# A change to a kernel

A Trainium2 kernel in Tile. Each change is traced through the code before it is run; then its result is given, and at the end why.

## The reference

~~~python
import math
import jax, jax.numpy as jnp
from jax import lax
import numpy as np
D_MODEL = 1024
BATCH = 1
SEQ = 1024
DEPTH = 2
N_A_LAYERS = DEPTH // 2
N_B_LAYERS = DEPTH - N_A_LAYERS
GLA_HEADS = 4
GLA_DK = D_MODEL // 2
GLA_DV = D_MODEL
GLA_HK = GLA_DK // GLA_HEADS
GLA_HV = GLA_DV // GLA_HEADS
GLA_GATE_RANK = 16
GLA_GATE_NORM = 16.0
GLA_CHUNK = 64
DIFF_HEADS = 8
DIFF_HD = D_MODEL // (2 * DIFF_HEADS)
DIFF_VD = 2 * DIFF_HD
DIFF_QK = DIFF_HEADS * 2 * DIFF_HD
DIFF_V = DIFF_HEADS * DIFF_VD
Q_BLOCK = 128
ROPE_THETA = 10000.0
D_FF = 2816
CONV_WIDTH = 3
EPS = 1e-6
kernel_name = 'yoco_gla_diffattn_convffn'
def rmsnorm(x, w):
    xf = x.astype(jnp.float32)
    y = xf * lax.rsqrt(jnp.mean(xf * xf, axis=-1, keepdims=True) + EPS)
    return (y * w.astype(jnp.float32)).astype(x.dtype)
def rope_tables(seq):
    pos = jnp.arange(seq, dtype=jnp.float32)
    inv = ROPE_THETA ** (-jnp.arange(0, DIFF_HD, 2, dtype=jnp.float32) / DIFF_HD)
    f = pos[:, None] * inv[None, :]
    emb = jnp.concatenate([f, f], axis=-1)
    return jnp.cos(emb), jnp.sin(emb)
def apply_rope(x, cos, sin):
    c = cos[None, :, None, None, :]
    s = sin[None, :, None, None, :]
    x1, x2 = jnp.split(x, 2, axis=-1)
    rot = jnp.concatenate([-x2, x1], axis=-1)
    return (x.astype(jnp.float32) * c + rot.astype(jnp.float32) * s).astype(x.dtype)
def gla_mix(h, w_qkvg, w_gk1, w_gk2, b_gk, onorm_w, w_o):
    B, S, _ = h.shape
    C = GLA_CHUNK
    N = S // C
    proj = h @ w_qkvg
    q, k, v, g = jnp.split(proj, [GLA_DK, 2 * GLA_DK, 2 * GLA_DK + GLA_DV], axis=-1)
    gk = jax.nn.log_sigmoid(((h @ w_gk1) @ w_gk2 + b_gk).astype(jnp.float32)) / GLA_GATE_NORM
    def heads_k(t):
        return t.astype(jnp.float32).reshape(B, N, C, GLA_HEADS, GLA_HK).transpose(0, 3, 1, 2, 4)
    q = heads_k(q) * (GLA_HK ** -0.5)
    k = heads_k(k)
    gk = heads_k(gk)
    v = v.astype(jnp.float32).reshape(B, N, C, GLA_HEADS, GLA_HV).transpose(0, 3, 1, 2, 4)
    b = jnp.cumsum(gk, axis=3)
    b_last = b[:, :, :, -1:, :]
    q_in = q * jnp.exp(b)
    k_in = k * jnp.exp(-b)
    k_end = k * jnp.exp(b_last - b)
    causal = jnp.tril(jnp.ones((C, C), dtype=bool))
    scores = jnp.einsum('bhncd,bhnjd->bhncj', q_in, k_in)
    scores = jnp.where(causal, scores, 0.0)
    o_intra = jnp.einsum('bhncj,bhnje->bhnce', scores, v)
    contrib = jnp.einsum('bhncd,bhnce->bhnde', k_end, v)
    decay = jnp.exp(b_last[:, :, :, 0, :])
    def step(state, inp):
        d, c = inp
        return d[..., None] * state + c, state
    init = jnp.zeros((B, GLA_HEADS, GLA_HK, GLA_HV), jnp.float32)
    _, s_prev = lax.scan(step, init, (jnp.moveaxis(decay, 2, 0), jnp.moveaxis(contrib, 2, 0)))
    s_prev = jnp.moveaxis(s_prev, 0, 2)
    o_inter = jnp.einsum('bhncd,bhnde->bhnce', q_in, s_prev)
    o = (o_intra + o_inter).transpose(0, 2, 3, 1, 4).reshape(B, S, GLA_HEADS, GLA_HV)
    o = rmsnorm(o.astype(h.dtype), onorm_w).reshape(B, S, GLA_DV)
    o = o * jax.nn.silu(g)
    return o @ w_o
def shared_kv(h, kv_norm_w, w_kv, cos, sin):
    B, S, _ = h.shape
    kv = rmsnorm(h, kv_norm_w) @ w_kv
    k, v = jnp.split(kv, [DIFF_QK], axis=-1)
    k = apply_rope(k.reshape(B, S, DIFF_HEADS, 2, DIFF_HD), cos, sin)
    v = v.reshape(B, S, DIFF_HEADS, DIFF_VD)
    return k, v
def diff_attn(h, k_sh, v_sh, w_q, lam_p, subln_w, w_o, lam_init, cos, sin):
    B, S, _ = h.shape
    q = apply_rope((h @ w_q).reshape(B, S, DIFF_HEADS, 2, DIFF_HD), cos, sin)
    lp = lam_p.astype(jnp.float32)
    lam = jnp.exp(jnp.sum(lp[0] * lp[1])) - jnp.exp(jnp.sum(lp[2] * lp[3])) + lam_init
    nqb = S // Q_BLOCK
    qb = jnp.moveaxis(q.reshape(B, nqb, Q_BLOCK, DIFF_HEADS, 2, DIFF_HD), 1, 0)
    kpos = jnp.arange(S)
    scale = DIFF_HD ** -0.5
    def block(args):
        qblk, i = args
        s = jnp.einsum('bqhcd,bkhcd->bhcqk', qblk, k_sh).astype(jnp.float32) * scale
        qpos = i * Q_BLOCK + jnp.arange(Q_BLOCK)
        mask = kpos[None, :] <= qpos[:, None]
        s = jnp.where(mask[None, None, None], s, -jnp.inf)
        p = jax.nn.softmax(s, axis=-1)
        a = p[:, :, 0] - lam * p[:, :, 1]
        return jnp.einsum('bhqk,bkhe->bqhe', a.astype(v_sh.dtype), v_sh)
    o = lax.map(block, (qb, jnp.arange(nqb)))
    o = jnp.moveaxis(o, 0, 1).reshape(B, S, DIFF_HEADS, DIFF_VD)
    o = rmsnorm(o, subln_w) * (1.0 - lam_init)
    return o.reshape(B, S, DIFF_V) @ w_o
def conv_ffn(h, w_in, conv_w, conv_b, w_out):
    S = h.shape[1]
    u = h @ w_in
    up = jnp.pad(u, ((0, 0), (CONV_WIDTH - 1, 0), (0, 0)))
    c = sum(up[:, j:j + S, :] * conv_w[j] for j in range(CONV_WIDTH)) + conv_b
    a, g = jnp.split(c, 2, axis=-1)
    return (jax.nn.silu(g) * a) @ w_out
def setup_inputs(seed: int = 0) -> dict:
    key = jax.random.key(seed)
    ks = jax.random.split(key, 24)
    def nrm(k, shape, scale):
        return jax.random.normal(k, shape, jnp.float32) * scale
    def gain(k, shape):
        return 1.0 + 0.02 * jax.random.normal(k, shape, jnp.float32)
    D = D_MODEL
    return {
        'x': nrm(ks[0], (BATCH, SEQ, D), 1.0),
        'attn_norm_w': gain(ks[1], (DEPTH, D)),
        'ffn_norm_w': gain(ks[2], (DEPTH, D)),
        'gla_w_qkvg': nrm(ks[3], (N_A_LAYERS, D, 2 * GLA_DK + 2 * GLA_DV), D ** -0.5),
        'gla_w_gk1': nrm(ks[4], (N_A_LAYERS, D, GLA_GATE_RANK), D ** -0.5),
        'gla_w_gk2': nrm(ks[5], (N_A_LAYERS, GLA_GATE_RANK, GLA_DK), GLA_GATE_RANK ** -0.5),
        'gla_b_gk': nrm(ks[6], (N_A_LAYERS, GLA_DK), 0.1),
        'gla_onorm_w': gain(ks[7], (N_A_LAYERS, GLA_HV)),
        'gla_w_o': nrm(ks[8], (N_A_LAYERS, GLA_DV, D), GLA_DV ** -0.5),
        'kv_norm_w': gain(ks[9], (D,)),
        'w_kv': nrm(ks[10], (D, DIFF_QK + DIFF_V), D ** -0.5),
        'diff_w_q': nrm(ks[11], (N_B_LAYERS, D, DIFF_QK), D ** -0.5),
        'diff_lambda': nrm(ks[12], (N_B_LAYERS, 4, DIFF_HD), 0.1),
        'diff_subln_w': gain(ks[13], (N_B_LAYERS, DIFF_VD)),
        'diff_w_o': nrm(ks[14], (N_B_LAYERS, DIFF_V, D), DIFF_V ** -0.5),
        'ffn_w_in': nrm(ks[15], (DEPTH, D, 2 * D_FF), D ** -0.5),
        'ffn_conv_w': nrm(ks[16], (DEPTH, CONV_WIDTH, 2 * D_FF), CONV_WIDTH ** -0.5),
        'ffn_conv_b': nrm(ks[17], (DEPTH, 2 * D_FF), 0.02),
        'ffn_w_out': nrm(ks[18], (DEPTH, D_FF, D), D_FF ** -0.5),
        'final_norm_w': gain(ks[19], (D,)),
    }
def reference(x, attn_norm_w, ffn_norm_w, gla_w_qkvg, gla_w_gk1, gla_w_gk2, gla_b_gk, gla_onorm_w, gla_w_o,
              kv_norm_w, w_kv, diff_w_q, diff_lambda, diff_subln_w, diff_w_o,
              ffn_w_in, ffn_conv_w, ffn_conv_b, ffn_w_out, final_norm_w):
    S = x.shape[1]
    cos, sin = rope_tables(S)
    h = x
    k_sh = None
    v_sh = None
    for l in range(DEPTH):
        if l == N_A_LAYERS:
            k_sh, v_sh = shared_kv(h, kv_norm_w, w_kv, cos, sin)
        a_in = rmsnorm(h, attn_norm_w[l])
        if l < N_A_LAYERS:
            h = h + gla_mix(a_in, gla_w_qkvg[l], gla_w_gk1[l], gla_w_gk2[l], gla_b_gk[l], gla_onorm_w[l], gla_w_o[l])
        else:
            j = l - N_A_LAYERS
            lam_init = 0.8 - 0.6 * math.exp(-0.3 * l)
            h = h + diff_attn(a_in, k_sh, v_sh, diff_w_q[j], diff_lambda[j], diff_subln_w[j], diff_w_o[j], lam_init, cos, sin)
        h = h + conv_ffn(rmsnorm(h, ffn_norm_w[l]), ffn_w_in[l], ffn_conv_w[l], ffn_conv_b[l], ffn_w_out[l])
    return rmsnorm(h, final_norm_w)
_drawn_inputs = setup_inputs
def setup_inputs(seed=0):
    import zlib
    import numpy as np
    out = dict(_drawn_inputs(seed))
    spreads = {}
    factors = {'ffn_norm_w': 2.716,
     'gla_onorm_w': 3.798,
     'kv_norm_w': 3.954,
     'diff_subln_w': 5.78,
     'final_norm_w': 2.83}
    for name, (base, spread) in spreads.items():
        noise = np.random.default_rng([zlib.crc32(name.encode()), seed]).standard_normal(out[name].shape)
        drawn = base * np.exp(spread * noise) if base else spread * noise
        out[name] = __import__('jax').numpy.asarray(drawn.astype(out[name].dtype))
    for name, factor in factors.items():
        out[name] = (out[name] * factor).astype(out[name].dtype)
    return out
~~~

## The kernel

This version passes the check below. Parts that the changes do not touch are left out, as marked.

~~~python
import math
from collections import deque
from contextlib import ExitStack
import concourse.bass as bass
import concourse.tile as tile
from concourse import mybir
from concourse._compat import with_exitstack
F32 = mybir.dt.float32
F32R = mybir.dt.float32r
BF16 = mybir.dt.bfloat16
AF = mybir.ActivationFunctionType
ALU = mybir.AluOpType
AX = mybir.AxisListType
P = 128
S = 1024
D = 1024
ND = D // P
NB = S // P
HALF = 512
EPS = 1e-6
GH, GK, GV, GR = 4, 128, 256, 16
AH, HD, VD = 8, 64, 128
DFF = 2816
NF = DFF // P
NSLOT = 44
T256 = 7
WIN = 4
LASTF = 3
VGP = 4
OGP = 4
LAM_INIT = 0.8 - 0.6 * math.exp(-0.3 * 1)
NEG = -3.0e38
# ... lines 33 to 59 left out
):
    nc = tc.nc
    PE, ACT, DVE, POOL = nc.tensor, nc.scalar, nc.vector, nc.gpsimd
    const = ctx.enter_context(tc.tile_pool(name="const", bufs=1))
    up = ctx.enter_context(tc.tile_pool(name="up", bufs=NSLOT))
    sm = ctx.enter_context(tc.tile_pool(name="sm", bufs=3))
    pp = ctx.enter_context(tc.tile_pool(name="pp", bufs=8, space=bass.MemoryType.PSUM))
    dram = ctx.enter_context(tc.tile_pool(name="dram", bufs=1, space=bass.MemoryType.DRAM))
    count = [0]
    def uid(s):
        count[0] += 1
        return f"{s}_{count[0]}"
    def U(name, dt=F32):
        return up.tile([P, 1026], dt, tag="u", name=uid(name))[:, 0:1024]
    def rawtile(name):
        return up.tile([P, 1024], F32, tag="raw", name=uid(name), bufs=4)
    def PS(name):
        return pp.tile([P, 512], F32, tag="p", name=uid(name))
    def H(hf):
        return slice(hf * HALF, (hf + 1) * HALF)
    def tt(eng, o, a, b, op):
        eng.tensor_tensor(out=o, in0=a, in1=b, op=op)
    def stt(eng, o, a, s, b, op0, op1):
        eng.scalar_tensor_tensor(out=o, in0=a, scalar=s, in1=b, op0=op0, op1=op1)
    def lo_of(eng, lo, x, hi, scale=1.0):
        stt(eng, lo, x, scale, hi.bitcast(F32), ALU.mult, ALU.subtract)
    ctx.enter_context(tc.manual_schedule(engines={PE.engine, ACT.engine, nc.sync.engine}))
    ACT.preload_act_table_set("natural_log_exp_and_others")
    gains_sb = const.tile([P, 6, ND], F32, name="gains_sb")
    nc.sync.dma_start(gains_sb, gains.rearrange("p (g d) -> p g d", g=6))
    ones = const.tile([P, P], F32, name="ones")
    POOL.memset(ones, 1.0)
    nhalf = const.tile([P, NB], F32, name="nhalf")
    POOL.memset(nhalf, -0.5)
    def gain(g, d):
        return gains_sb[:, g, d:d + 1]
# ... lines 96 to 103 left out
    def plan_ffn(l):
        for i in range(NF):
            plan.append((w_in[l, i], w_in[l, NF + i], "pair"))
    plan_ffn(0)
    def plan_v(c):
        for j in range(4):
            plan.append((w_v[c * 4 + j], (G_KV, 2 * j, 2)))
# ... lines 111 to 120 left out
    LOADS, AHEAD, WENG = 3, 2, DVE
    def emit_load():
        src, *g = plan[nxt[0]]
        nxt[0] += 1
        raw = rawtile("raw")
        nc.sync.dma_start(raw, src)
        if g[-1] == "pair":
            raw = raw, rawtile("raw")
            nc.sync.dma_start(raw[1], g[0])
        loaded.append((raw, g[-1]))
# ... lines 131 to 156 left out
    def halves(x, name, eng=None):
        t = U(name, F32R)
        ACT.activation(t[:, H(0)], x, AF.Copy)
        if eng is POOL:
            tt(POOL, t[:, H(1)], x, t[:, H(0)].bitcast(F32), ALU.subtract)
        else:
            lo_of(DVE, t[:, H(1)], x, t[:, H(0)])
        return t
# ... lines 165 to 183 left out
    def emit_piece():
        ready.append(next(pair[0]))
    def prefetch(n, eng=None):
        while len(ready) < n and (pair or loaded or nxt[0] < len(plan)):
            emit_split(eng)
        while nxt[0] < len(plan) and (not loaded if plan[nxt[0]][-1] == "pair" else
                                      len(loaded) + len(ready) < max(n, LOADS)):
            emit_load()
    def take():
        prefetch(1)
        r = ready.popleft()
        prefetch(AHEAD)
        return r
    def proj_half(w, X, hf, ps=None, ks=range(ND)):
        wh, wl = (t.rearrange("p (k n) -> p k n", k=ND) for t in w)
        o = PS("pf") if ps is None else ps
        for k in ks:
            xh, xl = X[k]
            PE.matmul(o, wh[:, k], xh[:, H(hf)], start=(k == 0), stop=False)
            PE.matmul(o, wl[:, k], xh[:, H(hf)], start=False, stop=False)
            PE.matmul(o, wh[:, k], xl[:, H(hf)], start=False, stop=(k == ND - 1))
        return o
    def proj_F(w, X):
        return [proj_half(w, X, hf) for hf in range(2)]
    def rsqrt_small(y, ssq_ps, n, width, eps=None):
        m = sm.tile([P, NB], F32, tag="rs_m", name=uid("rs_m"))[:, 0:width]
        t = sm.tile([P, NB], F32, tag="rs_t", name=uid("rs_t"))[:, 0:width]
        y0 = sm.tile([P, NB], F32, tag="rs_y", name=uid("rs_y"))[:, 0:width]
# ... lines 212 to 220 left out
    def bcast_rows(col8, hf):
        ps = PS("rb")
        for b in range(4):
            c = col8[:, 4 * hf + b:4 * hf + b + 1]
            PE.matmul(ps[:, b * P:(b + 1) * P], c.broadcast_to([P, P]), ident, start=True, stop=True)
        return ps
    def split(x, scale=1.0, eng=DVE):
        xh = U("xh", F32R)
        xl = U("xl", F32R)
        ACT.activation(xh, x, AF.Copy, scale=scale)
        if eng is POOL:
            tt(POOL, xl, x, xh.bitcast(F32), ALU.subtract)
        else:
            lo_of(DVE, xl, x, xh, scale)
        return xh, xl
    class Norm:
        pool_adds = ND - 1
        def __init__(self, g=None, want_split=True):
            self.X, self.n, self.g, self.want = [], 0, g, want_split
        def add(self, x):
            d = self.n
            self.n += 1
            if self.want:
                self.X.append(split(x, scale=1.0 if self.g is None else gain(self.g, d)))
            if d == 0:
                self.acc = U("ssq")
                ACT.activation(self.acc, x, AF.Square)
            else:
                sq = U("sq")
                ACT.activation(sq, x, AF.Square)
                tt(POOL if d < self.pool_adds else DVE, self.acc, self.acc, sq, ALU.add)
        def finish1(self):
            st = PS("st")
            for b in range(NB):
                PE.matmul(st[:, b:b + 1], self.acc[:, b * P:(b + 1) * P], ones[:, 0:1], start=True, stop=True)
            self.rtok = sm.tile([P, NB], F32, tag="rtok", name=uid("rtok"), bufs=2)
            rsqrt_small(self.rtok, st[:, 0:NB], D, NB)
        def finish2(self):
            self.rbc = U("rbc")
            for hf in range(2):
                DVE.tensor_copy(self.rbc[:, H(hf)], bcast_rows(self.rtok, hf))
    class Wide(Norm):
        pool_adds = ND // 2
        def __init__(self, g, hs):
            super().__init__(g, False)
            self.hs, self.xs, self.f = hs, [], {q: [] for q in ("11", "21", "22", "t1", "t2", "t3", "t4")}
# ... lines 267 to 290 left out
    class Late:
        def __init__(self, g=None):
            self.g, self.X, self.begun = g, [None] * ND, set()
            self.acc = U("ssq")
            self.rtok = sm.tile([P, NB], F32, tag="rtok", name=uid("rtok"), bufs=2)
            self.rbc = U("rbc")
# ... lines 297 to 313 left out
        def finish1(self, hf):
            st = PS("st")
            for b in range(4):
                c = hf * HALF + b * P
                PE.matmul(st[:, b:b + 1], self.acc[:, c:c + P], ones[:, 0:1], start=True, stop=True)
            rsqrt_small(self.rtok[:, 4 * hf:4 * hf + 4], st[:, 0:4], D, 4)
        def finish2(self, hf):
            DVE.tensor_copy(self.rbc[:, H(hf)], bcast_rows(self.rtok, hf))
            if self.g is None:
                return
            for d in range(ND):
                o = self.X[d][:, H(hf)]
                tt(POOL if d % 3 == 2 else DVE, o, o, self.rbc[:, H(hf)], ALU.mult)
                nc.sync.dma_start(out[d][:, H(hf)], o)
    hs = [[dram.tile([P, S], F32, name=f"hs{l}_{d}") for d in range(ND)] for l in range(2)]
    td = [[dram.tile([P, 7, 2, HALF], F32, name=f"td{l}_{j}") for j in range((NF // 2 + 1) // 2)] for l in range(2)]
# ... lines 330 to 336 left out
    X = nm.X
    tps = proj_F(take(), X)
    ident = const.tile([P, P], F32, name="ident")
# ... lines 340 to 345 left out
    bgk_sb = const.tile([P, GH], F32, name="bgk_sb")
# ... lines 347 to 351 left out
    def blocks(t):
        return t.rearrange("p (b t) -> p b t", t=P)
    class Decay:
        def __init__(self, hd):
            self.hd = hd
        def gate(self):
            bias = bgk_sb[:, self.hd:self.hd + 1]
            ab = U("ab")
            self.mn = U("mn")
            for hf in range(2):
                gp = PS("gp")
                PE.matmul(gp, g2h[:, self.hd * P:(self.hd + 1) * P], T[:, H(hf)], start=True, stop=True)
                ACT.activation(ab[:, H(hf)], gp, AF.Abs, bias=bias)
                DVE.tensor_scalar(out=self.mn[:, H(hf)], in0=gp, scalar1=bias, scalar2=0.0, op0=ALU.add, op1=ALU.min)
            ACT.activation(ab, ab, AF.Exp, scale=-1.0)
            ACT.activation(ab, ab, AF.Ln, bias=1.0)
            tt(POOL, self.mn, self.mn, ab, ALU.subtract)
        def scan(self):
            b = self.b = U("b")
            for n in range(NB):
                tk = slice(n * P, (n + 1) * P)
                DVE.tensor_tensor_scan(out=b[:, tk], data0=ones, data1=self.mn[:, tk], initial=0.0,
                                       op0=ALU.mult, op1=ALU.add)
            self.dm = U("dm")
            tt(POOL, blocks(self.dm), blocks(b), blocks(b)[:, :, 63:64].broadcast_to([P, NB, P]), ALU.subtract)
        def exps(self):
            self.ep = U("ep")
            ACT.activation(self.ep, self.dm, AF.Exp, scale=inv)
            ACT.activation(self.dm, self.dm, AF.Exp, scale=-inv)
            ACT.activation(self.b, self.b, AF.Exp, scale=inv)
            self.dec = sm.tile([P, NB], F32, tag="dec", name=uid("dec"), bufs=2)
            DVE.tensor_copy(self.dec, blocks(self.b)[:, :, P - 1])
    class Head:
        def __init__(self, hd):
            self.hd = hd
            self.V = [U("v"), U("v")]
            self.W = [U("wg"), U("wg")]
            self.og, self.a, self.ssq = {}, {}, {}
            self.st = None
        def q(self, hf):
            if hf == 0:
                self.w = take()
                self.qps = []
            self.qps.append(proj_half(self.w, X, hf))
        def q_out(self):
            self.qr = U("qr")
            for hf in range(2):
                tt(DVE, self.qr[:, H(hf)], self.qps[hf], nm.rbc[:, H(hf)], ALU.mult)
        def k(self, hf):
            if hf == 0:
                self.w = take()
                self.kps = []
            else:
                prefetch(VGP)
            self.kps.append(proj_half(self.w, X, hf))
        def k_out(self):
            self.km = U("kr")
            for hf in range(2):
                tt(DVE, self.km[:, H(hf)], self.kps[hf], nm.rbc[:, H(hf)], ALU.mult)
            del self.kps, self.qps, self.w
        def decayed(self, dk):
            self.dec = dk.dec
            tt(DVE, self.km, self.km, dk.dm, ALU.mult)
            self.qm = U("qm")
            stt(DVE, self.qm, self.qr, qscale, dk.ep, ALU.mult, ALU.mult)
            self.ke = U("ke")
            tt(POOL, blocks(self.ke), blocks(self.km), blocks(dk.ep)[:, :, P - 1:P].broadcast_to([P, NB, P]), ALU.mult)
            stt(DVE, self.qr, self.qr, qscale, dk.b, ALU.mult, ALU.mult)
            self.qi = self.qr
        def vg(self, n):
# ... lines 422 to 439 left out
            sg = sm.tile([P, GV], F32, tag="t256", name=uid("sg"), bufs=T256)
# ... lines 441 to 445 left out
        def scores(self, n):
# ... lines 447 to 451 left out
            sc = sm.tile([P, P], F32, tag="t128", name=uid("sc"), bufs=5)
# ... lines 453 to 456 left out
            if n < NB - 1:
                ket = sm.tile([P, P], F32, tag="t128", name=uid("ket"), bufs=5)
                DVE.tensor_copy(ket, wk[:, P:2 * P])
            self.a[n] = sc, ket, wk
        def outputs(self, n):
# ... lines 462 to 473 left out
            if n < NB - 1:
                s = sm.tile([P, GV], F32, tag="t256", name=uid("state"), bufs=T256)
                if n == 0:
                    DVE.tensor_copy(s, wk[:, 2 * P:4 * P])
                else:
                    stt(DVE, s, self.st, self.dec[:, n:n + 1], wk[:, 2 * P:4 * P], ALU.mult, ALU.add)
                self.st = s
            if i == 0:
                self.ssq[j] = sm.tile([P, NB], F32, tag="ossq", name=uid("ossq"), bufs=2)
            junk = sm.tile([P, GV], F32, tag="t256", name=uid("junk"), bufs=T256)
            ACT.activation(junk, o, AF.Square, accum_out=self.ssq[j][:, i:i + 1])
            w = self.W[j][:, i * GV:(i + 1) * GV]
            tt(DVE, w, o, w, ALU.mult)
        def norm(self, j):
            ro = sm.tile([P, NB], F32, tag="ro", name=uid("ro"), bufs=2)
            rsqrt_small(ro[:, 0:4], self.ssq[j][:, 0:4], GV, 4)
            for i in range(4):
                w = self.W[j][:, i * GV:(i + 1) * GV]
                ACT.activation(w, w, AF.Copy, scale=ro[:, i:i + 1])
        def turn(self, j):
            og = self.og[j] = U("og")
            for e in range(2):
                tp = PS("tp")
                for i in range(4):
                    PE.transpose(tp[:, i * P:(i + 1) * P], self.W[j][:, i * GV + e * P:i * GV + (e + 1) * P], ident)
                DVE.tensor_copy(og[:, H(e)], tp)
    od = [dram.tile([P, 2, S], F32, name=f"od{i}") for i in range(GH - 1)]
    def spill(hd, head, j):
        if hd < GH - 1:
            nc.sync.dma_start(od[hd][:, :, H(j)], head.og.pop(j).rearrange("p (e t) -> p e t", e=2))
    decs = [Decay(hd) for hd in range(GH)]
    hds = [None] * GH
    def begin(hd):
        hds[hd] = Head(hd)
    side = {}
    def after(hd, u, f, *a):
        side.setdefault(12 * hd + u, []).append((f, a))
    def gate_rank():
        tf = U("tf")
        for hf in range(2):
            tt(DVE, tf[:, H(hf)], tps[hf], nm.rbc[:, H(hf)], ALU.mult)
        ACT.activation(T, tf, AF.Copy)
        lo_of(DVE, T[32:64], tf[32:64], T[32:64])
    T = U("T", F32R)
    after(0, 1, nm.finish1)
    after(0, 3, nm.finish2)
    after(0, 3, gate_rank)
    for f, u in ((lambda: hds[0].q_out(), 3), (lambda: hds[0].k_out(), 3), (decs[0].gate, 4), (decs[0].scan, 5),
                 (decs[0].exps, 6), (lambda: hds[0].decayed(decs[0]), 6)):
        after(0, u, f)
    for hd in range(GH):
        lag = 3 if hd == 0 else 0
        def call(name, *a, hd=hd):
            getattr(hds[hd], name)(*a)
        if hd > 0:
            after(hd, 1, call, "q_out")
            after(hd, 3, call, "k_out")
            after(hd, 3, lambda hd=hd: hds[hd].decayed(decs[hd]))
        for n in range(NB):
            after(hd, 5 + n + lag, call, "scores", n)
            after(hd, 6 + n + lag, call, "outputs", n)
        for j in range(2):
            after(hd, 9 + 4 * j + lag, call, "norm", j)
            after(hd, 11 + 4 * j + lag, call, "turn", j)
            after(hd, 11 + 4 * j + lag, lambda hd=hd, j=j: spill(hd, hds[hd], j))
        if hd < GH - 1:
            after(hd, 9, decs[hd + 1].gate)
            after(hd, 10, decs[hd + 1].scan)
            after(hd, 11, decs[hd + 1].exps)
    O = []
    def og_load(k):
        t = rawtile("ogr")
        nc.sync.dma_start(t, od[k // 2][:, k % 2])
        O.append(split(t))
    for k in range(OGP):
        after(GH - 1, 12 - OGP + k, og_load, k)
    def run_side(u):
        for f, a in side.pop(u, ()):
            f(*a)
    for hd in range(GH):
        begin(hd)
        for u in range(12):
            if u < 2:
                hds[hd].q(u)
            elif u < 4:
                hds[hd].k(u - 2)
            else:
                hds[hd].vg(u - 4)
            run_side(12 * hd + u)
    del X
    nf = Wide(G_FFN0, hs[0])
    wos = [take() for _ in range(2)]
    pss = [[PS("wo"), PS("wo")] for _ in range(2)]
    for k in range(ND - 2):
        for d in range(2):
            for hf in range(2):
                proj_half(wos[d], O, hf, pss[d][hf], [k])
        run_side(12 * GH + k)
        if k + OGP < ND - 2:
            og_load(k + OGP)
    prev = hds[GH - 1]
    for e in range(2):
        oh, ol = U("oh", F32R), U("ol", F32R)
        for j in range(2):
            src = prev.og[j][:, H(e)]
            ACT.activation(oh[:, H(j)], src, AF.Copy)
            lo_of(DVE, ol[:, H(j)], src, oh[:, H(j)])
        O.append((oh, ol))
    for d in range(ND):
        t = U("h")
        nc.sync.dma_start(t, xT[d])
        if d >= 2:
            wos.append(take())
            pss.append([None, None])
        for hf in range(2):
            ps = proj_half(wos[d], O, hf, pss[d][hf], range(ND - 2 if d < 2 else 0, ND))
            tt(DVE, t[:, H(hf)], ps, t[:, H(hf)], ALU.add)
        wos[d] = None
        nf.add(t)
    del O, wos, pss, t
    cv = const.tile([P, 2, 2 * NF, 4], F32, name="cv")
    nc.sync.dma_start(cv, conv.rearrange("p (l f c) -> p l f c", l=2, c=4))
    def ffn(l, nm, g):
        nonlocal AHEAD
        nonlocal LOADS
        F = nm.f
        FS = ("11", "t2", "21", "t3", "t1", "t4", "22")
        up_tiles = {}
        def mid(i, n, o):
            ua, ug = up_tiles[i]
            a1, a2, g1, g2 = (t[:, 2 + q * HALF:2 + (q + 1) * HALF] for t in (ua, ug) for q in range(2))
            if n == 0:
                ACT.activation(a1, o, AF.Copy)
            elif n == 1:
                tt(DVE, a2, o, a1, ALU.add)
                if i == 0:
                    POOL.tensor_copy(a1, g2)
            elif n == 2:
                tt(DVE, g2 if i == 0 else a1, o, a1, ALU.add)
            elif n == 3:
                tt(DVE, g1, o, a2, ALU.add)
            elif n == 4:
                tt(DVE, g2, o, g1, ALU.add)
                tt(DVE, a2, o, a2, ALU.add)
            elif n == 5:
                tt(DVE, g1, o, g1, ALU.add)
                tt(POOL, ug[:, 2:2 + S], ug[:, 2:2 + S], nm.rbc, ALU.mult)
            else:
                tt(DVE, a2, o, a2, ALU.add)
                tt(POOL, ua[:, 2:2 + S], ua[:, 2:2 + S], nm.rbc, ALU.mult)
        def product(i, n):
            if n == 0:
                ut = [up.tile([P, 1026], F32, tag="u", name=uid("u")) for _ in range(2)]
                for t in ut:
                    POOL.memset(t[:, 0:2], 0.0)
                up_tiles[i] = ut
            w = take()
            o = PS("pf")
            fs = F[FS[n]]
            for k in range(ND // 2):
                wh, wl = w[:, k * P:(k + 1) * P], w[:, HALF + k * P:HALF + (k + 1) * P]
                xh, xl = fs[k][:, H(0)], fs[k][:, H(1)]
                PE.matmul(o, wh, xh, start=(k == 0), stop=False)
                PE.matmul(o, wl, xh, start=False, stop=False)
                PE.matmul(o, wh, xl, start=False, stop=(k == ND // 2 - 1))
            return o
        def conv_0(f, ut):
            c = U("c")
            ACT.activation(c, ut[:, 2:2 + S], AF.Identity, scale=cv[:, l, f, 2:3], bias=cv[:, l, f, 3:4])
            return c
        def conv_1(f, ut, c):
            stt(DVE, c, ut[:, 1:1 + S], cv[:, l, f, 1:2], c, ALU.mult, ALU.add)
            stt(DVE, c, ut[:, 0:S], cv[:, l, f, 0:1], c, ALU.mult, ALU.add)
        ca, cg = {}, {}
        def conv_a(i):
            ca[i] = conv_0(i, up_tiles[i][0])
            conv_1(i, up_tiles[i][0], ca[i])
            up_tiles[i][0] = None
        def conv_g0(i):
            cg[i] = conv_0(NF + i, up_tiles[i][1])
            conv_1(NF + i, up_tiles.pop(i)[1], cg[i])
        def conv_g1(i):
            gt = cg.pop(i)
            ACT.activation(gt, gt, AF.Silu)
            a = ca.pop(i)
            tt(DVE, a, a, gt, ALU.mult)
            ca["m" if i % 2 == 0 else "a"] = a
            if i % 2 == 1:
                mix(i)
        spills = []
        def spill_m():
            for dst, src in spills:
                nc.sync.dma_start(dst, src.rearrange("p (n t) -> p n t", n=2) if len(dst.shape) == 3 else src)
            spills.clear()
        def mix(i):
            m, a = ca.pop("m"), ca.pop("a")
            b11, b12, b21, b22 = m[:, H(0)], m[:, H(1)], a[:, H(0)], a[:, H(1)]
            q, e = divmod(i // 2, 2)
            dst = td[l][q][:, :, e]
            t, u = U("mt"), U("mt")
            tt(POOL, t[:, H(0)], b12, b11, ALU.subtract)
            tt(POOL, t[:, H(1)], b22, t[:, H(0)], ALU.subtract)
            tt(POOL, b12, b22, b12, ALU.subtract)
            tt(POOL, u[:, H(0)], b21, t[:, H(1)], ALU.subtract)
            spills.extend([(dst[:, 2:4], a), (dst[:, 0:2], m), (dst[:, 4:6], t), (dst[:, 6], u[:, H(0)])])
        NJ = NF // 2
        CG = (0, 1, 2, 4, 6)
        SRC = (0, 1, 5, 4, 3, 6, 2)
        E, O, lp, rp, rraw, acc, ht = {}, {}, {}, {}, {}, {}, []
        t1, t2 = {}, {}
        def load_w(f):
            t = (O if f % 2 else E)[f // 2] = U("wo")
            nc.sync.dma_start(t, w_out[l, f])
        def load_r(n, j):
            if n < 7:
                r = rraw[n, j] = rawtile("tr")
                k = min(2, NJ - j)
                nc.sync.dma_start(r[:, 0:k * HALF].rearrange("p (e t) -> p e t", e=k), td[l][j // 2][:, SRC[n], 0:k])
        def factors(n, j):
            a, b = ((w[j][:, H(0)], w[j][:, H(1)]) if j in w else (None, None) for w in (E, O))
            if n == 0:
                x = a[0]
            elif n == 1:
                x = U("ws")[:, H(0)]
                tt(POOL, x, a[0], a[1], ALU.subtract)
            elif n == 2:
                x = a[0]
                tt(POOL, a[1], a[1], b[1], ALU.add)
                tt(DVE, x, a[1], x, ALU.subtract)
            elif n == 3:
                x = a[1]
            elif n == 4:
                x = a[0]
                tt(POOL, x, b[0], x, ALU.subtract)
                del E[j]
            elif n == 5:
                x = b[1]
            else:
                x = b[0]
                del O[j]
            lp[n, j] = halves(x, "lp")
            rp[n, j] = halves(rraw[n, j - j % 2][:, H(j % 2)], "rp")
            if j % 2 == 1 or j == NJ - 1:
                del rraw[n, j - j % 2]
        def unit(n, j, d):
            if (n, d) not in acc:
                acc[n, d] = PS("out")
            o, w, x = acc[n, d], lp[n, j], rp[n, j]
            wh, wl = w[:, d * P:(d + 1) * P], w[:, HALF + d * P:HALF + (d + 1) * P]
            PE.matmul(o, wh, x[:, H(0)], start=(j == 0), stop=False)
            PE.matmul(o, wl, x[:, H(0)], start=False, stop=False)
            PE.matmul(o, wh, x[:, H(1)], start=False, stop=(j == NJ - 1))
        def gather(n, d):
            o = acc.pop((n, d))
            if n < 2:
                t = (t1, t2)[n]
                if d % 2 == 0:
                    t[d // 2] = U("pt")
                ACT.activation(t[d // 2][:, H(d % 2)], o, AF.Copy)
                return
            h11, h12, h21, h22 = (ht[k][:, H(q)] for k in (d, d + 4) for q in range(2))
            if n == 2:
                p1, p7 = t1[d // 2][:, H(d % 2)], t2[d // 2][:, H(d % 2)]
                tt(POOL, h11, h11, p1, ALU.add)
                tt(DVE, p1, o, p1, ALU.add)
                tt(DVE, p7, p1, p7, ALU.add)
                tt(POOL, h12, h12, p1, ALU.add)
                tt(POOL, h21, h21, p7, ALU.add)
                tt(DVE, h22, h22, p7, ALU.add)
                if d % 2 == 1:
                    del t1[d // 2], t2[d // 2]
            elif n == 3:
                tt(DVE, h12, o, h12, ALU.add)
                tt(DVE, h22, o, h22, ALU.add)
            elif n == 4:
                tt(DVE, h12, o, h12, ALU.add)
            elif n == 5:
                tt(DVE, h21, o, h21, ALU.add)
            else:
                tt(DVE, h11, o, h11, ALU.add)
                sink.add(d, 0, ht[d])
        AHEAD = WIN
        for i in range(NF):
            for p, n in enumerate(range(7) if i else (0, 2, 1, 3, 4, 5, 6)):
                if i == NF - 1:
                    AHEAD, LOADS = min(WIN, 6 - p), 0
                    if p > 0:
                        load_w(2 * p - 2)
                    if p in (3, 5):
                        load_r(0, p - 3)
                    if p > 4:
                        factors(0, p - 5)
                mid(i, n, product(i, n))
                if i == NF - 1:
                    del F[FS[n]]
                if i == 0 and n == 1:
                    nm.finish1()
                if i == 0 and n == 4:
                    nm.finish2()
                if i > 0 and n == 2:
                    conv_a(i - 1)
                if i > 0 and n == 3:
                    conv_g0(i - 1)
                    if i < NF - 1:
                        conv_g1(i - 1)
                if n == 4:
                    spill_m()
        steps = [(n, j) for n in range(7) for j in range(NJ)]
        for g_, (n, j) in enumerate(steps):
            if g_ == CG[0]:
                conv_g1(NF - 2)
            if g_ == CG[1]:
                conv_a(NF - 1)
            if g_ == CG[2]:
                conv_g0(NF - 1)
            if g_ == CG[3]:
                conv_g1(NF - 1)
            if g_ == CG[4]:
                spill_m()
            if 0 <= g_ + 6 < NJ:
                load_w(2 * (g_ + 6))
            if 8 <= g_ < 8 + NJ:
                load_w(2 * (g_ - 8) + 1)
            if 19 <= g_ < 19 + ND:
                t = U("h")
                nc.sync.dma_start(t, hs[l][g_ - 19])
                ht.append(t)
            if g_ + 4 < len(steps) and steps[g_ + 4][1] % 2 == 0:
                load_r(*steps[g_ + 4])
            if g_ + 2 < len(steps):
                factors(*steps[g_ + 2])
            if n == 4 and j == NJ - 1:
                sink = Late(g)
            if n == 6:
                AHEAD, LOADS = 2, 3
                if j > 5:
                    prefetch(min(4, j - 5))
                if j >= NJ - LASTF:
                    continue
            for d in range(4):
                unit(n, j, d)
            del lp[n, j], rp[n, j]
            if j == NJ - 1:
                for d in range(4):
                    gather(n, d)
            if n == 5 and j < ND:
                sink.add(j, 1, ht[j])
            if n == 5 and j == ND:
                sink.finish1(1)
            if n == 5 and j == ND + 2:
                sink.finish2(1)
            if n == 6 and j < 4:
                sink.add(j + 4, 0, ht[j + 4])
        for d in range(4):
            for j in range(NJ - LASTF, NJ):
                unit(6, j, d)
            gather(6, d)
        lp.clear()
        rp.clear()
        return sink
    nkv = ffn(0, nf, None)
    first[0] = True
    AHEAD = 2
    lp = U("lp")[:, 0:4 * HD].rearrange("p (a d) -> p a d", a=4)
    nc.sync.dma_start(lp, lam_p.rearrange("p (a d) -> p a d", a=4))
    sub_sb = const.tile([P, 1], F32, name="sub_sb")
    nc.sync.dma_start(sub_sb, subln)
    maskb = const.tile([P, P], BF16, name="maskb")
    identb = const.tile([P, P], BF16, name="identb")
    DVE.tensor_copy(identb, ident)
    mraw = U("mraw")[:, 0:P]
    nc.sync.dma_start(mraw, maskb_t)
    DVE.tensor_copy(maskb, mraw)
    X = nkv.X
    ls = sm.tile([P, 2], F32, tag="ls", name="ls", bufs=1)
    lj = U("lj")[:, 0:2 * HD].rearrange("p (a d) -> p a d", a=2)
    for j in range(2):
        tt(DVE, lj[:, j], lp[:, 2 * j], lp[:, 2 * j + 1], ALU.mult)
    DVE.tensor_reduce(out=ls, in_=lj, axis=AX.X, op=ALU.add)
    le = sm.tile([P, 2], F32, tag="le", name="le", bufs=1)
    ACT.activation(le, ls, AF.Exp)
    nlam = const.tile([P, 1], F32, name="nlam")
    tt(DVE, nlam, le[:, 1:2], le[:, 0:1], ALU.subtract)
    DVE.tensor_scalar(out=nlam, in0=nlam, scalar1=-LAM_INIT, scalar2=None, op0=ALU.add)
    sub_w = const.tile([P, 1], F32, name="sub_w")
    DVE.tensor_scalar(out=sub_w, in0=sub_sb, scalar1=1.0 - LAM_INIT, scalar2=None, op0=ALU.mult)
    vd = [dram.tile([NB, P, 512], F32, name=f"vd{c}") for c in range(2)]
    kd = [dram.tile([P, S], F32, name=f"kd{i}") for i in range(AH)]
    qd = [dram.tile([P, S], F32, name=f"qd{i}") for i in range(AH)]
    def v_block(c, n, ws):
        vp = PS("vp")
        tk = slice(n * P, (n + 1) * P)
        for k in range(ND):
            xh, xl = X[k]
            wh = ws[k // 2][0][:, H(k % 2)]
            wl = ws[k // 2][1][:, H(k % 2)]
            PE.matmul(vp, xh[:, tk], wh, start=(k == 0), stop=False)
            PE.matmul(vp, xh[:, tk], wl, start=False, stop=False)
            PE.matmul(vp, xl[:, tk], wh, start=False, stop=(k == ND - 1))
        return vp
    def v_out(c, n, vp):
        vt = U("vt")[:, 0:512]
        ACT.activation(vt, vp, AF.Copy, scale=nkv.rtok[:, n:n + 1])
        nc.sync.dma_start(vd[c][n], vt)
    vws = {}
    def v_unit(c, k, n):
        if k == 0:
            vws[c] = [take() for _ in range(4)]
        vp = v_block(c, n, vws[c])
        if k == NB - 1:
            del vws[c]
        return vp
    pend = []
    for c in range(2):
        for k, n in enumerate((4, 5, 6, 7, 0, 1, 2, 3)):
# ... lines 889 to 904 left out
    def rope_end():
        while tails:
            dst, y, xw = tails.popleft()
            tt(POOL, xw, xw, sinr, ALU.mult)
            tt(POOL, y, y, xw, ALU.add)
            nc.sync.dma_start(dst, y)
# ... lines 911 to 929 left out
    def kq_units(hh):
        return [(rope_unit, dst, sc, hf, part) for dst, sc in ((kd[hh], 1.0), (qd[hh], HD ** -0.5))
                for hf in range(2) for part in range(2)]
    class Attn:
        def __init__(self, hh):
            self.KS, self.q, self.qb = [], [], {}
            self.p, self.ah, self.al, self.sp, self.sq = {}, {}, {}, {}, {}
            self.hh, self.raw, self.vraw = hh, deque(), deque()
# ... lines 938 to 952 left out
        def k_stack(self):
            r = self.raw.popleft()
            hi = U("sh", F32R)
            ACT.activation(hi, r, AF.Copy)
            tt(POOL, hi[HD:P], r[HD:P], hi[HD:P].bitcast(F32), ALU.subtract)
            self.KS.append(hi)
        def v_split(self):
            self.vh, self.vl = split(self.vraw.popleft(), eng=POOL)
        def q_split(self, i):
            qs = slice(i * P, (i + 1) * P)
            qh = sm.tile([P, 2 * P], F32R, tag="t256", name=uid("qh"), bufs=T256)
            ql = sm.tile([P, 2 * P], F32R, tag="t256", name=uid("ql"), bufs=T256)
            for c in range(2):
                o = slice(c * P, (c + 1) * P)
                ACT.activation(qh[:, o], self.q[c][:, qs], AF.Copy)
                tt(POOL, ql[:, o], self.q[c][:, qs], qh[:, o].bitcast(F32), ALU.subtract)
            self.qb[i] = qh, ql
        def begin(self):
            self.osb = U("osb")
            self.ss = sm.tile([P, NB], F32, tag="ss", name=uid("ss"), bufs=2)
            self.s2 = sm.tile([P, NB], F32, tag="s2", name=uid("s2"), bufs=2)
        def scores(self, i):
            L = (i + 1) * P
# ... lines 976 to 990 left out
        def weights(self, i):
            L = (i + 1) * P
            sps = self.sp.pop(i)
            mx = sm.tile([P, 2, 2], F32, tag="mx", name=uid("mx"))
            sums = sm.tile([P, 2, 2], F32, tag="sums", name=uid("sums"))
# ... lines 996 to 1010 left out
        def combine(self, i):
            L = (i + 1) * P
            es, sums = self.p[i]
            if L > HALF:
                tt(DVE, sums[:, :, 0], sums[:, :, 0], sums[:, :, 1], ALU.add)
            rc = sm.tile([P, 2], F32, tag="rc", name=uid("rc"))
            DVE.reciprocal(rc[:, 0:1], sums[:, 1, 0:1])
            stt(DVE, rc[:, 1:2], sums[:, 0, 0:1], nlam, rc[:, 0:1], ALU.mult, ALU.mult)
            stt(DVE, es[0][:, 0:L], es[1][:, 0:L], rc[:, 1:2], es[0][:, 0:L], ALU.mult, ALU.add)
            stt(DVE, self.s2[:, i:i + 1], sums[:, 0, 0:1], EPS, sums[:, 0, 0:1], ALU.mult, ALU.mult)
# ... lines 1021 to 1041 left out
        def values(self, p):
# ... lines 1043 to 1051 left out
            sq = sm.tile([P, 256], F32, tag="t256", name=uid("osq"), bufs=T256)
# ... lines 1053 to 1055 left out
        def squares(self, p):
            st = PS("sv")
            sq = self.sq.pop(p)
            for j in range(2):
                PE.matmul(st[:, j:j + 1], sq[:, j * P:(j + 1) * P], ones[:, 0:1], start=True, stop=True)
            DVE.tensor_copy(self.ss[:, 2 * p:2 * p + 2], st[:, 0:2])
        def norm(self):
            self.ro = sm.tile([P, NB], F32, tag="ro", name=uid("ro"), bufs=2)
            rsqrt_small(self.ro, self.ss, VD, NB, self.s2)
        def finish(self):
            for hf in range(2):
                stt(DVE, self.osb[:, H(hf)], self.osb[:, H(hf)], sub_w, bcast_rows(self.ro, hf), ALU.mult, ALU.mult)
    osp = [dram.tile([P, S], F32, name=f"osp{i}") for i in range(AH - 2)]
    h, on, wdo = [], [], {}
    n1 = Wide(G_FFN1, hs[1])
    def residual(d):
        t = U("h")
        tt(DVE, t, X[d][0].bitcast(F32), X[d][1].bitcast(F32), ALU.add)
        X[d] = None
        h.append(t)
    osr = deque()
    def o_load(q):
        t = U("osr")
        nc.sync.dma_start(t, osp[q])
        osr.append(t)
    def o_split():
        on.append(split(osr.popleft()))
# ... lines 1083 to 1109 left out
    AHEAD, LOADS = 1, 2
# ... lines 1111 to 1118 left out
    WENG = DVE
    fill = {s: [] for s in range(-2, steps)}
    def spread(units, s0, s1):
        n = s1 - s0 + 1
        for s in range(n):
            fill[s0 + s] += units[len(units) * s // n:len(units) * (s + 1) // n]
# ... lines 1125 to 1131 left out
    for s in range(-2, steps + 5):
# ... lines 1133 to 1185 left out
        if s == steps - 1:
            AHEAD, LOADS, WENG = 2, 3, DVE
# ... lines 1188 to 1201 left out
def _layout(inputs):
# ... lines 1203 to 1207 left out
    def pd(v):
        return v.reshape(-1, P).T
    a["gains"] = c(np.concatenate([pd(f["attn_norm_w"][0]), pd(f["ffn_norm_w"][0]), pd(f["ffn_norm_w"][1]),
                                   pd(f["kv_norm_w"]), pd(f["attn_norm_w"][1]), pd(f["final_norm_w"])], axis=1))
    def kt(w, k0=0, nk=ND):
        return w.reshape(ND, P, -1)[k0:k0 + nk].transpose(1, 0, 2).reshape(P, -1)
# ... lines 1214 to 1234 left out
    def cols(w):
        return c(np.stack([kt(w[:, i * P:(i + 1) * P]) for i in range(w.shape[1] // P)]))
    a["w_go"] = cols(f["gla_w_o"][0])
    a["w_in"] = c(np.stack([cols(f["ffn_w_in"][l]) for l in range(2)]))
    cw = np.concatenate([f["ffn_conv_w"], f["ffn_conv_b"][:, None]], axis=1)
    a["conv"] = c(cw.reshape(2, 4, 2 * NF, P).transpose(3, 0, 2, 1).reshape(P, -1))
    a["w_out"] = c(f["ffn_w_out"].reshape(2, NF, P, D))
    wkv = f["w_kv"]
    a["w_v"] = c(np.stack([kt(wkv[:, 1024 + g * 512:1024 + (g + 1) * 512], 2 * j, 2) for g in range(2) for j in range(4)]))
    def rope_cols(w):
        return cols(w.reshape(D, AH, 2, 2, HD // 2).transpose(0, 1, 3, 2, 4).reshape(D, D))
# ... lines 1246 to 1259 left out
_INS = ["xT", "gains", "gk1", "gk2", "bgk", "onorm", "w_gla", "w_go", "w_in", "conv", "w_out", "w_v", "w_k", "w_q",
        "lam_p", "subln", "w_do", "cos_t", "sin_t", "ident_t", "maskb_t"]
def kernel(**inputs):
# ... lines 1263 to 1268 left out
    for name in _INS:
        arrays[f"in_{name}"] = a[name]
        args.append(nc.dram_tensor(f"in_{name}", a[name].shape, mybir.dt.from_np(a[name].dtype),
                                   kind="ExternalInput").ap())
    args.append(nc.dram_tensor("out_0", (ND, P, S), F32, kind="ExternalOutput").ap())
# ... lines 1274 to 1279 left out
~~~

## The check

Each version is built for the chip and then run in the instruction-level simulator with its race detector on. The run must end, and the outputs must be finite and agree with the reference within bounds. A version can fail by a data race, a semaphore race, a deadlock, NaN or inf, wrong values, a read of memory that it has not written, or a refusal by the build. The simulator fills memory that was never written with NaN and refuses most reads of bytes that still belong to an earlier tile. Tile gives a tile its slot at its first write; tiles of one tag take their slots in the order in which the code first writes them, while other ready work may be reordered; a deadlock over slots is found when the kernel is built. The race detector takes semaphore waits and drains, with what follows from them, as order. Queue order serves between TensorE's matmuls and transposes, except in the row-tile case below; on another engine it does not order a compute instruction's write after an earlier compute instruction's read, whatever the distance. It also counts as data races, when nothing orders them, two engines on one PSUM bank and 32-partition quadrant, reads included; two matmuls from different row tiles of one tiling mode into one bank and quadrant; and two Pool instructions in which different Q7 cores both read or both write the same 16 partitions, the cores being counted from each operand's start partition. A wait on an engine's compute instruction covers its earlier compute instructions. Most reads of SBUF or PSUM bytes last written under another tensor's name are refused, padding included.

## Change 1, to the kernel above

~~~diff
--- before.py
+++ after.py
@@ -677,7 +677,7 @@
             tt(POOL, u[:, H(0)], b21, t[:, H(1)], ALU.subtract)
             spills.extend([(dst[:, 2:4], a), (dst[:, 0:2], m), (dst[:, 4:6], t), (dst[:, 6], u[:, H(0)])])
         NJ = NF // 2
-        CG = (0, 1, 2, 4, 6)
+        CG = (0, 1, 3, 4, 7)
         SRC = (0, 1, 5, 4, 3, 6, 2)
         E, O, lp, rp, rraw, acc, ht = {}, {}, {}, {}, {}, {}, []
         t1, t2 = {}, {}
~~~

### Trace

1. One hunk, one line: `CG = (0, 1, 2, 4, 6)` becomes `CG = (0, 1, 3, 4, 7)`.
   - `CG[2]` moves `conv_g0(NF - 1)` from step 2 to step 3. It touches one `U("c")` tile of tag "u", `up_tiles` and `cg`.
   - `CG[4]` moves the last `spill_m()` from step 6 to step 7. It touches sync-queue DMAs into `td[l][...]` and the life of the tag "u" tiles that they read.
   - No shape, PSUM bank or explicit semaphore changes.

2. `CG[2]`: does `conv_g0(21)` still precede its consumer? `conv_g1(21)` runs at `CG[3]`, still 4, and pops `cg[21]`, which is now set at step 3. `up_tiles.pop(21)` needs index 0 dealt with first, and `conv_a(21)` runs at step 1. The last `mid(21, 6, ...)` precedes the steps loop, so `ug` is complete. The Python order holds.

3. `CG[2]` and slots: the `U("c")` tile is now first written after step 2's `load_w(16)` and the `halves` of `factors(0, 4)`, and before step 3's `load_w(18)`. ACT writes it in program order at step 3. Its inputs are earlier writes to `ug`, and its consumers are DVE work. The tile is requested one step later, so fewer slots are held during step 2. The `ug` slot is released one step later. A full count of the 44 slots cannot be formed, since `emit_split` and parts of `Wide` are left out. The printed lines show no cycle from this.

4. `CG[4]`: which data does the last `spill_m()` carry? For i = 21 inside the product loop, `if i < NF - 1: conv_g1(i - 1)` skips `conv_g1(20)`, so it is called at step 0. Index 20 is even, so it only stores `ca["m"]`. At step 4 `conv_g1(21)` stores "a" and calls `mix(21)`.
   - In `mix(21)`, `divmod(21 // 2, 2)` = `divmod(10, 2)` = (5, 0), so `dst = td[l][5][:, :, 0]`.
   - Four pairs enter `spills`: planes 2:4, 0:2, 4:6 and 6. No DMA is issued there.
   - The earlier pair, `mix(19)`, has 19 // 2 = 9, giving q = 4, e = 1. It is called at i = 20, n = 3 and spilled at i = 20, n = 4. So `td[l][5]` has no other writer than this last spill.

5. Who reads `td[l][5]`, and when? The loads are issued by `if g_ + 4 < len(steps) and steps[g_ + 4][1] % 2 == 0: load_r(*steps[g_ + 4])`. With NJ = 11:
   - Before the loop: `load_r(0, 0)` and `load_r(0, 2)`, q = 0 and 1.
   - g_ = 0: (0, 4), q = 2. g_ = 2: (0, 6), q = 3. g_ = 4: (0, 8), q = 4, written long before.
   - g_ = 6: (0, 10), q = 5, k = min(2, 1) = 1. The source is `td[l][5][:, SRC[0], 0:1]`, that is plane 0, e = 0.

6. Order at g_ = 6: formerly `if g_ == CG[4]: spill_m()` stood earlier in the same trip than this `load_r`, so the writes were traced before the read. Now g_ = 6 issues the load, and the spill comes only at g_ = 7. Could scheduling put the write first? Both are `nc.sync.dma_start`, and the sync engine is in `manual_schedule`. Dependencies also follow tracing order, so the later write becomes a write after read on plane 0 and must wait for the load. No other call empties `spills` between steps 4 and 7.

7. Is the early read harmless? At g_ = 8 `factors(0, 10)` calls `halves(rraw[0, 10][:, H(0)], "rp")`, and `unit(0, 10, d)` feeds it to the matmuls that close the first product. The value is used. In layer 0 the DRAM tile `td0_5` has had no write at all when the load runs, so the load reads unwritten, NaN-filled bytes. Layer 1 would repeat this with `td1_5`.

8. Tiles held longer: m, a, t and u stay until step 7. `load_w` is not called at g_ = 5, 6 or 7 (`g_ + 6 < NJ` ends at 4, and the other range begins at 8). Only two `halves` tiles per step are added meanwhile. No deadlock is shown.

9. Forecast: the fault of steps 5 to 7 is met on every schedule, at the first FFN's step 6: `load_r(0, 10)` reads `td0_5` before any write. A refused read of never-written memory is expected first. NaN spreading through `halves`, or a build refusal of a tile read without a slot, are the lesser possibilities.

Verdict before the run: it reads memory that it has not written, or goes out of bounds (chance of passing: 2 in 100).

### Result

The version produced NaN or inf.

~~~text
NonfiniteError: td0_5_99 has 65536 nan elements, 100%
~~~

## Trying a fix

Steps 5 to 7 of the trace found this: `td0_5` is `td[0][5]`, and 65536 is 128 × 512, its one-block read by `load_r(0, 10)`, all NaN. The load must follow the last spill; moving it to step 7 keeps both new `CG` entries.

~~~diff
--- before.py
+++ after.py
@@ -791,4 +791,5 @@
             if g_ == CG[4]:
                 spill_m()
+                load_r(0, NJ - 1)
             if 0 <= g_ + 6 < NJ:
                 load_w(2 * (g_ + 6))
@@ -799,5 +800,5 @@
                 nc.sync.dma_start(t, hs[l][g_ - 19])
                 ht.append(t)
-            if g_ + 4 < len(steps) and steps[g_ + 4][1] % 2 == 0:
+            if g_ + 4 != NJ - 1 and g_ + 4 < len(steps) and steps[g_ + 4][1] % 2 == 0:
                 load_r(*steps[g_ + 4])
             if g_ + 2 < len(steps):
~~~

Both layers now write plane 0 before reading it, and step 8's `factors(0, 10)` still finds its tile. The raw tiles keep their order: (0, 8), (0, 10) and (1, 0) are live at step 7, three of four slots. Tag "u" allocation is as in the version that already built. The remaining risk is a later fault that the NaN stop hid, such as one around the moved `conv_g0`; it looks small. Chance of passing: 94 in 100.

The patched version passed the check.

The passing run confirms that the ordered write and read cure the fault in both layers, and that no second fault was hidden behind it; the patched version was not run on a chip. Both new `CG` entries stay. The patch gives up one step of the load's lead: it is issued at step 7 for its use at step 8. Setting `CG[4]` back to 6 is another place to mend, untried here.

## Why change 1 failed

Dependencies follow the tracing order, so a write traced after a read waits for that read instead of feeding it. In the kernel before the change `CG[4]` = 6 placed `spill_m()` earlier in the same trip as the load, so the write was traced first.

A chip would be harmed too: the code makes it multiply whatever the DRAM tile held before.

The trace in hindsight. Steps 4 to 6 decided it, and they hold. The verdict named the right read but the wrong label: the run reported NaN, which step 9 had put among the lesser possibilities, not a refused read of unwritten memory.

Step 3 is false in "its consumers are DVE work": after `conv_1` on DVE, `ACT.activation(gt, gt, AF.Silu)` also reads and writes that tile. The step's slot sum could not be formed by hand, as `emit_split` and parts of `Wide` are left out.

A deadlock over slots is found when the kernel is built, so the build of the failing version bears out steps 3 and 8, which saw none. That run did not reach the layer 1 repeat in step 7; the patched version ran through both layers and showed no second fault.

To carry over. When a deferred store to DRAM is moved, list the first load of the bytes that it writes, including loads issued steps ahead, and check that the store is still issued before it in code order.
